# A change to a kernel

A Trainium2 kernel in Tile. Each change is traced through the code before it is run; then its result is given, and at the end why.

## The inputs

From the reference program:

~~~python
D_MODEL = 1024
BATCH = 1
SEQ = 1024
DEPTH = 1
GDN_HEAD_K = 128
GDN_HEAD_V = 128
GDN_HEADS = D_MODEL // GDN_HEAD_V
GDN_CONV = 4
GDN_CHUNK = 64
GDN_QK_DIM = GDN_HEADS * GDN_HEAD_K
GDN_V_DIM = GDN_HEADS * GDN_HEAD_V
GDN_CONV_DIM = 2 * GDN_QK_DIM + GDN_V_DIM
ATT_HEAD_DIM = 128
ATT_HEADS = D_MODEL // ATT_HEAD_DIM
ATT_KV_HEADS = 2
ATT_Q_DIM = ATT_HEADS * ATT_HEAD_DIM
ATT_KV_DIM = ATT_KV_HEADS * ATT_HEAD_DIM
IDX_HEADS = 8
IDX_DIM = 64
TOPK_MAX = 256
Q_BLOCK = 128
ROPE_THETA = 500000.0
ROPE_FRACTION = 4
D_FF = 4 * D_MODEL
EPS = 1e-6
IN_SPLITS = (GDN_CONV_DIM, GDN_V_DIM, GDN_HEADS, GDN_HEADS,
             ATT_Q_DIM, ATT_KV_DIM, ATT_KV_DIM,
             IDX_HEADS * IDX_DIM, IDX_DIM, IDX_HEADS,
             D_MODEL, D_MODEL)
IN_PROJ_DIM = (GDN_CONV_DIM + GDN_V_DIM + 2 * GDN_HEADS + ATT_Q_DIM + 2 * ATT_KV_DIM
               + IDX_HEADS * IDX_DIM + IDX_DIM + IDX_HEADS + 2 * D_MODEL)
kernel_name = "hybrid_gdn_dsa_gated_merge"
def setup_inputs(seed: int = 0) -> dict:
    key = jax.random.key(seed)
    ks = jax.random.split(key, 14)
    f32 = jnp.float32
    def gain(k, n):
        return 1.0 + 0.02 * jax.random.normal(k, (DEPTH, n), f32)
    x = jax.random.normal(ks[0], (BATCH, SEQ, D_MODEL), f32)
    norm_mix_g = gain(ks[1], D_MODEL)
    w_in = jax.random.normal(ks[2], (DEPTH, D_MODEL, IN_PROJ_DIM), f32) * D_MODEL ** -0.5
    conv_w = jax.random.normal(ks[3], (DEPTH, GDN_CONV, GDN_CONV_DIM), f32) * GDN_CONV ** -0.5
    a_log = jnp.log(jax.random.uniform(ks[4], (DEPTH, GDN_HEADS), f32, 1.0, 16.0))
    dt = jnp.exp(jax.random.uniform(ks[5], (DEPTH, GDN_HEADS), f32, math.log(1e-3), math.log(1e-1)))
    dt_bias = dt + jnp.log(-jnp.expm1(-dt))
    gdn_norm_g = gain(ks[6], GDN_HEAD_V)
    q_norm_g = gain(ks[7], ATT_HEAD_DIM)
    k_norm_g = gain(ks[8], ATT_HEAD_DIM)
    w_out = jax.random.normal(ks[9], (DEPTH, D_MODEL, D_MODEL), f32) * D_MODEL ** -0.5
    norm_mlp_g = gain(ks[10], D_MODEL)
    w_mlp_up = jax.random.normal(ks[11], (DEPTH, D_MODEL, D_FF), f32) * D_MODEL ** -0.5
    w_mlp_down = jax.random.normal(ks[12], (DEPTH, D_FF, D_MODEL), f32) * D_FF ** -0.5
    return {"x": x, "norm_mix_g": norm_mix_g, "w_in": w_in, "conv_w": conv_w,
            "a_log": a_log, "dt_bias": dt_bias, "gdn_norm_g": gdn_norm_g,
            "q_norm_g": q_norm_g, "k_norm_g": k_norm_g, "w_out": w_out,
            "norm_mlp_g": norm_mlp_g, "w_mlp_up": w_mlp_up, "w_mlp_down": w_mlp_down}
def setup_inputs(seed=0):
    import zlib
    import numpy as np
    out = dict(_drawn_inputs(seed))
    spreads = {}
    factors = {'norm_mix_g': 3.883,
     'gdn_norm_g': 8.0,
     'q_norm_g': 8.0,
     'k_norm_g': 8.0,
     'norm_mlp_g': 11.997}
    for name, (base, spread) in spreads.items():
        noise = np.random.default_rng([zlib.crc32(name.encode()), seed]).standard_normal(out[name].shape)
        drawn = base * np.exp(spread * noise) if base else spread * noise
        out[name] = __import__('jax').numpy.asarray(drawn.astype(out[name].dtype))
    for name, factor in factors.items():
        out[name] = (out[name] * factor).astype(out[name].dtype)
    return out
~~~

## The kernel

This version passes the check below. Parts that the changes do not touch are left out, as marked.

~~~python
import math
from contextlib import ExitStack
import numpy as np
import concourse.bass as bass
import concourse.tile as tile
from concourse import mybir
F32 = mybir.dt.float32
F32R = mybir.dt.float32r
BF16 = mybir.dt.bfloat16
F16 = mybir.dt.float16
I32 = mybir.dt.int32
AF = mybir.ActivationFunctionType
OP = mybir.AluOpType
# ... lines 14 to 16 left out
P = 128
S = 1024
D = 1024
NB = S // P
# ... lines 21 to 28 left out
LOW = -1.0e38
# ... lines 30 to 43 left out
def body(tc, a, out, dbg=None):
    nc = tc.nc
    ctx = ExitStack()
    V, A, G, PE, SY = nc.vector, nc.scalar, nc.gpsimd, nc.tensor, nc.sync
    def pool(name, bufs=1, side=None, space=None):
        kw = {}
        if space is not None:
            kw["space"] = space
        elif side is not None:
            kw["side"] = side
        if space is not DRAM:
            kw["reuse_waits"] = "tile"
        es = ExitStack()
        p = es.enter_context(tc.tile_pool(name=name, bufs=bufs, **kw))
        return p, es
    def dump(name, ap):
        if dbg and name in dbg:
            SY.dma_start(dbg[name], ap)
    w_in = a["w_in"][0]
    w_out = a["w_out"][0]
    w_up = a["w_mlp_up"][0]
    w_down = a["w_mlp_down"][0]
    x = a["x"][0]
    out = out[0]
    padl, padl_es = pool("padl", side="left")
    ones32 = padl.tile([P, 32], F32, name="padl")
    G.memset(ones32, 1.0)
    cst, cst_es = pool("cst", side="left")
    dr, dr_es = pool("dr", space=DRAM)
    htp, ht_es = pool("htp", side="left")
    mkp, mk_es = pool("mkp", side="left")
    scp, sc_es = pool("scp", side="left")
    w8, w8_es = pool("w8", side="right")
    ix, ix_es = pool("ix", side="right")
    pd, pd_es = pool("pd", bufs=2, space=PSUM)
    p1, p1_es = pool("p1", bufs=2, space=PSUM)
    ps_, ps_es = pool("ps_", bufs=2, space=PSUM)
    def slot(i, shape, dt):
        return w8.tile(shape, dt, name=f"w{i}")
    wv = Weave(tc)
    V_, A_, G_, PE_, SY_ = (wv.engine(e, n) for e, n in ((V, "V"), (A, "A"), (G, "G"), (PE, "PE"), (SY, "SY")))
    def rsq_w(pl, dst, src, n, tag, apart=True):
        t = pl.tile([P, max(n, 4)], F32, name=tag + "t")[:, :n]
        V_.tensor_scalar(dst.bitcast(I32), src.bitcast(I32), -0.5, float(0x5F3759DF), op0=OP.mult, op1=OP.add)
        for _ in range(3):
            if apart:
                yield
            V_.scalar_tensor_tensor(t, dst, -0.5, src, op0=OP.mult, op1=OP.mult)
            if apart:
                yield
            V_.tensor_tensor(t, t, dst, op=OP.mult)
            if apart:
                yield
            V_.scalar_tensor_tensor(dst, t, 1.5, dst, op0=OP.add, op1=OP.mult)
# ... lines 98 to 133 left out
    def load(u):
        if u == 0:
            raws[u] = ix.tile([P, KT, P], F32, name="iq", bufs=2)
            G_.memset(raws[u][:, :, 88:], 0.0)
# ... lines 138 to 141 left out
    def loads():
        G_.memset(ones, 1.0)
        for sign in (1, -1):
            G_.affine_select(ident, ident if sign < 0 else ones, pattern=[[-sign, P]], compare_op=OP.is_ge, fill=0.0,
# ... lines 146 to 207 left out
    def turn_raw():
        rks.extend([scores[qb][:, o:o + HALF] for qb, o in ((7, 0), (7, HALF), (6, 0), (5, 0), (4, 0), (3, 0))])
# ... lines 210 to 224 left out
        yield ("rk", 1)
# ... lines 226 to 231 left out
    def raw_out(k, ps):
# ... lines 233 to 238 left out
        wv.done("rk", k)
    def norm1(half):
        bs = slice(half * 4, half * 4 + 4)
        for tb in (4, 6, 7, 5) if half else range(4):
# ... lines 243 to 247 left out
            if tb in (3, 5):
                junk = ix.tile([P, S], F32, name="ikl")
                V_.tensor_tensor_reduce(out=junk, in0=xs[tb], in1=xs[tb], op0=OP.mult, op1=OP.add, scale=1.0,
                                        scalar=0.0, accum_out=nss[:, tb:tb + 1])
                continue
            junk = scp.tile([P, S], BF16, name="tkeq")
            A_.activation(junk, xs[tb], AF.Square, accum_out=nss[:, tb:tb + 1])
# ... lines 255 to 258 left out
        yield from rsq_w(cst, nr[:, bs], nms[:, bs], 4, "n2", apart=False)
# ... lines 260 to 271 left out
        wv.t = t
# ... lines 273 to 291 left out
    def weights(us):
        for u in us:
# ... lines 294 to 309 left out
            for js in ((0, 1),) if u == 1 else [(j,) for j in range(KT // kn)]:
# ... lines 311 to 318 left out
                for j in js:
                    hi, lo, src = sp[j]
                    eng, nm = (G_, "G") if 0 else (V_, "V")
# ... lines 322 to 388 left out
    def dense():
        jobs = [(0, 0), (1, 0), (0, 1), (1, 1), (1, 2)]
        jobs += [(2, t) for t in range(3)] + [(3, 0)] + [(u, t) for u in (5, 6) for t in range(4)]
        for u, t2 in jobs:
            if u in WIDE:
                yield from wide_dense()
                continue
            nm = units[u][0]
            if u == 0 and t2 == 0:
# ... lines 398 to 401 left out
                for k in range(KT):
                    yield ("rk", k)
# ... lines 404 to 477 left out
    def misc_post():
# ... lines 479 to 493 left out
        yield from rope(ix, ikv, ropeI, NB, 0, 1, 8, "ri", V_)
# ... lines 495 to 547 left out
        V_.tensor_copy(c64(gc), pg[:, 0, :64])
        V_.tensor_copy(c64(gx).rearrange("p (h b) -> p b h", h=H), pg[:, 0, :64].rearrange("p (b h) -> p b h", h=H))
        V_.tensor_scalar(c64(ngc), pg[:, 0, :64], -1.0, None, op0=OP.mult)
        A_.activation(c64(egl), pg[:, 1, :64], AF.Exp)
        yield
        V_.tensor_tensor(c64(egd), pg[:, 1, :64], c64(gc), op=OP.subtract)
        A_.activation(eg, gc, AF.Exp)
        yield
        A_.activation(egd, egd, AF.Exp)
        pg = p1.tile([P, 4, P], F32, name="tp")
        PE_.transpose(pg[:64, 0, :], c64(gx), ident)
        yield
        gr = ix.tile([64, P], F32, name="gt")
# ... lines 561 to 568 stand in the diff
        for p in range(3):
            if u or p:
                yield ("iqw", u - (p == 0), (p - 1) % 3)
            qs = ix.tile([P, 2, 4, P], F32R, name="iqs", bufs=1)
            s_ = slice(2 * p, 2 * p + 2)
            A_.activation(qs[:, :, :, 0:64], q[:, s_], AF.Copy)
            yield
            V_.tensor_tensor(qs[:, :, :, 64:128], q[:, s_], qs[:, :, :, 0:64].bitcast(F32), op=OP.subtract)
            yield
            f = qs.bitcast(F32).rearrange("p b h k -> p (b h k)")
            t = ix.tile([P, S], F32, name="iqn")
            for half in range(2):
                hs = slice(half * HALF, (half + 1) * HALF)
# ... lines 582 to 598 left out
    def iq_post(u, out):
        q = out.rearrange("p b (h d) -> p b h d", h=4)
        yield ("pout", u + 1, 2)
        yield from rope(ix, q, ropeI, 6, 2, 4, 8, "rq", V_)
# ... lines 603 to 607 left out
        def flush(n):
            while len(pend) > n:
                qb, hd, rl, n_ = pend.pop(0)
                sc = iw[:, qb, hd:hd + 1]
                if hd == 0:
                    V_.tensor_scalar(scores[qb], rl[:, :n_], sc, None, op0=OP.mult)
                else:
                    V_.scalar_tensor_tensor(scores[qb], rl[:, :n_], sc, scores[qb], op0=OP.mult, op1=OP.add)
                if hd == 7:
                    G_.affine_select(scores[qb][:, n_ - P:], scores[qb][:, n_ - P:], pattern=[[-1, P]],
                                     compare_op=OP.is_ge, fill=LOW, base=0, channel_multiplier=1)
                    wv.done("scores", qb)
        for qb in range(2, NB):
# ... lines 621 to 640 left out
    def proj_post(ready, key, nm, t, b0, nb, nh):
# ... lines 642 to 646 left out
        if nm != "av":
# ... lines 648 to 651 left out
            for b in range(nb):
                yield "A"
                for hh in range(nh):
                    junk = ix.tile([P, P], BF16, name="hj")
                    A_.activation(junk, v[:, b, hh, :], AF.Square, accum_out=ss[:, b, hh:hh + 1])
# ... lines 657 to 662 left out
            yield from rsq_w(ix, rf, sf, 16, "hr")
# ... lines 664 to 666 left out
            G_.tensor_tensor(g, g, gain[:, None, :].to_broadcast([P, 16, P]), op=OP.mult)
            yield from rope(ix, v, ropeA, nb, b0, nh, 16, "ra", G_)
        yield
        SY_.dma_start(dst, t)
        wv.done("put", *key)
        yield
        wv.done("stored", *key)
    MK = dr.tile([NB, P, S], BF16, name="MK")
    masks = {qb: scores[qb].bitcast(BF16)[:, :(qb + 1) * P] for qb in range(2, NB)}
    thr = scp.tile([P, 6], F32, name="thr")
    cand = scp.tile([P, 6], F32, name="cand")
    cnt = scp.tile([P, 6], F32, name="cnt")
    tmp = scp.tile([P, 6], I32, name="tki")
    def search(cs, acts):
# ... lines 681 to 693 stand in the diff
                                     op0=OP.is_ge, op1=OP.add, accum_out=cnt[:, qb - 2:qb - 1])
                lim, ok, fail = float(TOPK), OP.is_ge, OP.is_lt
            else:
                for qb in acts:
                    yield "A"
                    junk = scp.tile([P, S], F16, name="tkcm")
                    A_.activation(junk, full[qb], AF.Sign, scale=-1.0, bias=cand[:, qb - 2:qb - 1],
                                  accum_out=cnt[:, qb - 2:qb - 1])
                lim, ok, fail = float(S - 2 * TOPK), OP.is_le, OP.is_gt
            yield
            ci, ti = cand[:, cs].bitcast(I32), tmp[:, cs]
            if bit == 31:
                V_.tensor_scalar(thr[:, cs].bitcast(I32), cnt[:, cs], lim, -1.0, op0=ok, op1=OP.add)
# ... lines 707 to 715 left out
        if first_:
            wv.done("search", 0)
            return
        for qb in acts:
            wv.add(8, above(qb))
    def above(act):
        cs = slice(act - 2, act - 1)
        nxt = scp.tile([P, 2], F32, name="nxt", bufs=2)
# ... lines 724 to 727 left out
        V_.tensor_scalar(junk[:, :n], scores[act], thr[:, cs], None, op0=OP.is_gt, op1=OP.add, accum_out=cnt[:, cs])
        for p_, c0 in enumerate((0, HALF)):
# ... lines 730 to 732 left out
            V_.tensor_scalar(big[:, :c1 - c0], scores[act][:, c0:c1], thr[:, cs], BIG, op0=OP.is_le, op1=OP.mult)
            V_.tensor_tensor_reduce(out=big[:, :c1 - c0], in0=scores[act][:, c0:c1], in1=big[:, :c1 - c0],
                                    op0=OP.add, op1=OP.min, scale=1.0, scalar=BIG, accum_out=nxt[:, p_:p_ + 1])
        yield
        V_.tensor_tensor(nxt[:, 0:1], nxt[:, 0:1], nxt[:, 1:2], op=OP.min)
        tm, ti, ni = tmp[:, cs], thr[:, cs].bitcast(I32), nxt[:, 0:1].bitcast(I32)
        V_.tensor_scalar(tm, cnt[:, cs], float(TOPK), -1.0, op0=OP.is_ge, op1=OP.mult)
        yield
        V_.tensor_tensor(ni, ni, ti, op=OP.bitwise_xor)
        yield
        V_.tensor_tensor(ni, ni, tm, op=OP.bitwise_and)
        yield
        V_.tensor_tensor(ti, ti, ni, op=OP.bitwise_xor)
        yield
# ... lines 747 to 752 stand in the diff
        for qb in range(2, NB):
            yield "V"
            junk = scp.tile([P, S], F16, name="tkeq")
            V_.tensor_scalar(junk[:, :(qb + 1) * P], scores[qb], thr[:, qb - 2:qb - 1], None,
                             op0=OP.is_gt, op1=OP.add, accum_out=cnt[:, qb - 2:qb - 1])
        yield
        V_.tensor_scalar(need, cnt, -1.0, float(TOPK), op0=OP.mult, op1=OP.add)
        for qb in range(2, NB):
            n = (qb + 1) * P
            th = thr[:, qb - 2:qb - 1]
            eq = scp.tile([P, S], F16, name="tkeq")
            cum = scp.tile([P, S], F16, name="tkcm")
            yield "V"
            V_.tensor_scalar(eq[:, :n], scores[qb], th, None, op0=OP.is_equal)
# ... lines 767 to 772 left out
            V_.scalar_tensor_tensor(eq[:, :n], scores[qb], th, cum[:, :n], op0=OP.is_gt, op1=OP.add)
# ... lines 774 to 777 left out
        for qb in range(2):
            m = scp.tile([P, 2, P], BF16, name="tkcm")
            G_.memset(m[:, 0, :], 0.0)
            G_.affine_select(m[:, 1, :], m[:, 0, :], pattern=[[-1, P]], compare_op=OP.is_ge, fill=NEG, base=0,
                             channel_multiplier=1)
            yield
            SY_.dma_start(MK[qb, :, :(qb + 1) * P], m[:, 1 - qb:, :])
        wv.done("masks")
    wv.add(0, loads())
    wv.add(0, gain())
    wv.add(0, weights(range(1, 2)))
    wv.add(2, vectors())
    wv.add(9, warm())
    for half in range(2):
        wv.add(half, norm1(half))
    wv.add(0, turn_raw())
    wv.add(1, weights(range(1)))
    wv.add(1, weights(range(2, 3)))
# ... lines 796 to 802 stand in the diff
    SG = [dr.tile([4, P, S], F32, name=f"SG_{g}") for g in range(2)]
    ZA = [dr.tile([NB, 4, 32, 32], F32, name=f"ZA{h}") for h in range(H)]
    ZU = [dr.tile([NB * 4, 8, 4, 32], F32, name=f"ZU{h}") for h in range(H)]
    TO = [dr.tile([S, P], F32, name=f"TO{h}") for h in range(H - 1)]
    TD = {(h, c): dr.tile([S, P], F32, name=f"TD{c}{h}") for h in range(H) for c in "kqv"}
    blk = lambda t, b: t[:, b * P:(b + 1) * P]
    st = [dict() for _ in range(H)]
    gunits = [(0, "k"), (0, "q"), (0, "v"), (1, "k")]
    for h in range(H):
        gunits += [(g, c) for g, c in ((h + 1, "q"), (h + 2, "k"), (h, "z"), (h + 1, "v"), (h, "a")) if g < H]
        if h == 0:
            gunits += [(g, "b") for g in range(EARLY)]
    gunits += [(h, "b") for h in range(EARLY, H)]
# ... lines 816 to 869 left out
    def gate(u):
# ... lines 871 to 875 left out
        for half in range(2):
            hs = slice(half * HALF, (half + 1) * HALF)
# ... lines 878 to 892 left out
    def conv(u):
        h, c = gunits[u]
        ct = ctile[c] + h
        yield ("gp",)
# ... lines 897 to 900 left out
        G_.memset(cu[:, 0:3], 0.0)
# ... lines 902 to 915 left out
        o = (gq if c == "v" else gp).tile([P, S], F32, name={"k": "kt", "q": "qt", "v": "t4"}[c],
# ... lines 917 to 934 left out
    def by_tokens(h, c, o, t, u):
        for half in range(2):
            hs = slice(half * HALF, (half + 1) * HALF)
# ... lines 938 to 952 left out
    def keys(h):
# ... lines 954 to 958 left out
        es = gp.tile([P, NB, P], F32, name="es", bufs=3)
        am = gq.tile([P, NB, P], F32, name="am", bufs=2)
        um = slot(3, [P, NB, P], F32) if h % 3 == 2 else gp.tile([P, NB, P], F32, name="um", bufs=2)
# ... lines 962 to 973 left out
        for half in range(2):
            hs = slice(half * 4, half * 4 + 4)
            yield tt.ready
            ps, slot_ = tt.get()
            for i in range(4):
                b = half * 4 + i
                PE_.matmul(ps[:, i, :], blk(kt, b), blk(kt, b), start=True, stop=True)
            yield
            V_.tensor_tensor(am[:, hs, :], ps, es[:, hs, :], op=OP.mult)
            tt.free(slot_)
        rk = gp.tile([P, NB], F32, name="rk", bufs=2)
        ke = gp.tile([P, NB], F32, name="ke", bufs=2)
        yield ("kss", h)
        V_.tensor_scalar(ke, st[h]["kss"], 4 * EPS, None, op0=OP.add)
        yield
        yield from rsq_w(gp, rk, ke, NB, "rk")
        ck = gp.tile([P, NB], F32, name="ck", bufs=2)
        av = gp.tile([P, NB], F32, name="av", bufs=3)
        nb_ = gp.tile([P, NB], F32, name="nb", bufs=3)
        yield
        V_.tensor_tensor(av, rk, beta[:, :, h], op=OP.mult)
        yield
        V_.tensor_tensor(ck, rk, av, op=OP.mult)
        V_.tensor_scalar(av, av, 0.5, None, op0=OP.mult)
        yield
        V_.scalar_tensor_tensor(nb_, ck, -1.0, eg[:, :, h], op0=OP.mult, op1=OP.mult)
        V_.tensor_tensor(am, am, ck[:, :, None].to_broadcast([P, NB, P]), op=OP.mult)
        for half in range(2):
            hs = slice(half * 4, half * 4 + 4)
            G_.affine_select(es[:, hs, :], es[:, hs, :], pattern=[[0, 4], [1, P]], compare_op=OP.is_ge,
                             fill=0.0, base=0, channel_multiplier=-1)
# ... lines 1005 to 1020 left out
        for j in range(31):
            w, m = j // 4 + 1, 31 - j
            G_.tensor_tensor(stmp[:, :w, :m], sx[:, :w, j:j + 1].to_broadcast([P, w, m]),
                             sa[:, j + 1:, j][:, None, :].to_broadcast([P, w, m]), op=OP.mult)
            G_.tensor_tensor(sx[:, :w, j + 1:], sx[:, :w, j + 1:], stmp[:, :w, :m], op=OP.subtract)
# ... lines 1026 to 1028 left out
        G_.memset(um, 0.0)
# ... lines 1030 to 1036 left out
    def squares(h, c):
# ... lines 1038 to 1043 left out
        t, slot_ = ot.get()
# ... lines 1045 to 1047 left out
        ss = st[h][c + "ss"] = gp.tile([P, NB], F32, name=c + "ss", bufs=2 if c == "k" else 3)
        for b in range(NB):
            A_.activation(blk(t, b), blk(t, b), AF.Square, accum_out=ss[:, b:b + 1])
# ... lines 1051 to 1054 left out
    def decayed(h):
# ... lines 1056 to 1058 left out
        kd = gp.tile([P, NB, P], F32, name="kd", bufs=2)
# ... lines 1060 to 1068 left out
    def turn_attention():
        yield ("scan", 0)
        todo = [("k", b) for b in range(0, NB, 2)] + [(g, qb) for qb in (0, 7, 1, 6, 2, 3, 5, 4) for g in range(2)]
        for w, b in todo:
            yield ot.ready
            t, slot_ = ot.get()
# ... lines 1075 to 1090 left out
    def join(h):
# ... lines 1092 to 1102 left out
        for b in range(NB):
            for p_ in range(2):
                lo_, hi_, c_ = slice(64 * p_, 64 * p_ + 32), slice(64 * p_ + 32, 64 * p_ + 64), 64 * p_ + 32 * (b % 2)
# ... lines 1106 to 1108 left out
        for p_ in range(2):
            for e in range(2):
                lo_, c_ = slice(64 * p_, 64 * p_ + 32), 64 * p_ + 32 * e
# ... lines 1112 to 1114 left out
        for b in range(NB):
            for p_ in range(2):
                lo_ = slice(64 * p_, 64 * p_ + 32)
# ... lines 1118 to 1123 left out
        for p_ in range(2):
            lo_, hi_ = slice(64 * p_, 64 * p_ + 32), slice(64 * p_ + 32, 64 * p_ + 64)
# ... lines 1126 to 1149 left out
    def queries(h):
# ... lines 1151 to 1155 left out
        for half in range(2):
            hs = slice(half * 4, half * 4 + 4)
            yield tt.ready
            ps, slot_ = tt.get()
# ... lines 1160 to 1167 left out
    def values(h):
# ... lines 1169 to 1171 left out
        vv = gp.tile([P, NB, P], F32, name="vv", bufs=2)
# ... lines 1173 to 1183 left out
    def scan(h):
# ... lines 1185 to 1192 left out
        oss = gp.tile([P, NB], F32, name="oss", bufs=2)
        d["oss"] = oss
        sta = None
        for b in range(NB):
            p_o = po.tile([P, 2, P], F32, name="oo")
            if b:
# ... lines 1199 to 1202 left out
                r = gp.tile([P, P], F32, name="sr", bufs=1)
                V_.scalar_tensor_tensor(r, p_ks, nb_[:, b:b + 1], vv[:, b, :], op0=OP.mult, op1=OP.add)
                qs = gp.tile([P, P], F32, name="sqs", bufs=1)
# ... lines 1206 to 1212 left out
            vn = gp.tile([P, P], F32, name="svn", bufs=2)
# ... lines 1214 to 1220 left out
            if b < NB - 1:
                sn = gp.tile([P, P], F32, name="sst", bufs=2)
# ... lines 1223 to 1232 left out
            junk = gp.tile([P, P], BF16, name="gj")
            A_.activation(junk, oo[:, b, :], AF.Square, accum_out=oss[:, b:b + 1])
        wv.done("scan", h)
        wv.add(4, output(h))
    def output(h):
        yield ("gate", (h, "a"))
        yield ("qss", h)
        if h:
            yield ("out", h - 1)
        oss, qss, oo, og = (st[h][k] for k in ("oss", "qss", "vv", "kt"))
        fo = gp.tile([P, NB], F32, name="fo", bufs=2)
        fe = gp.tile([P, NB], F32, name="fe", bufs=2)
        V_.tensor_scalar(fe, qss, 4 * EPS, 128 * EPS, op0=OP.add, op1=OP.mult)
        yield
        V_.scalar_tensor_tensor(fe, oss, 1.0 / P, fe, op0=OP.mult, op1=OP.add)
        yield
        yield from rsq_w(gp, fo, fe, NB, "fo")
        yield
        V_.tensor_tensor(oo, oo, fo[:, :, None].to_broadcast([P, NB, P]), op=OP.mult)
        yield
        if h < H - 1:
            of = oo.rearrange("p b c -> p (b c)")
            yield ot.ready
            og, slot_ = ot.get()
            for half in range(2):
                hs = slice(half * HALF, (half + 1) * HALF)
                yield "V"
                V_.transpose(og[:, hs], of[:, hs])
            yield
            dst = TO[h].rearrange("(y i) (r j) -> r i y j", i=32, r=4)
            for r in range(4):
                SY_.dma_start(dst[r], og[32 * r:32 * r + 32].rearrange("p (y j) -> p y j", j=32))
            yield
# ... lines 1266 to 1269 left out
            for half in range(2):
                hs = slice(half * HALF, (half + 1) * HALF)
# ... lines 1272 to 1274 left out
            og = of
        else:
            for half in range(2):
                yield tt.ready
                ps, slot_ = tt.get()
                for i in range(4):
                    PE_.transpose(ps[:, i, :], oo[:, half * 4 + i, :], ident)
                yield
                hs = slice(half * HALF, (half + 1) * HALF)
                V_.scalar_tensor_tensor(og[:, hs], ps.rearrange("p a b -> p (a b)"), g025, zzs[h][:, hs],
                                        op0=OP.mult, op1=OP.mult)
                tt.free(slot_)
                yield
# ... lines 1288 to 1294 stand in the diff
    for u in (6, 5):
        wv.run(until=("put", u))
    ps_es.close()
    p1_es.close()
    ix_es.close()
    tp, tp_es = pool("tp", side="right")
    gp, gp_es = pool("gp", side="right")
    gq, gq_es = pool("gq", side="right")
    pt, pt_es = pool("pt", space=PSUM)
    tt = Ring(pt, [P, 4, P], "tt", 2)
    ot = Ring(gp, [P, S], "ot", 2)
# ... lines 1306 to 1312 stand in the diff
    wv.run(until=("at", 1, 4))
    for c in "kqv":
        wv.run(until=("turned", c, H - 1))
    for es in (gq_es, sc_es, mk_es):
        es.close()
    pB, pB_es = pool("pB", side="left")
    last = len(gunits) - 1
    kTh = [pB.tile([P, S], F32R, name=f"kTh{g}") for g in range(2)]
    kTl = [pB.tile([P, S], F32R, name=f"kTl{g}") for g in range(2)]
    vh = [pB.tile([P, NB, P], F32R, name="vh0"), None]
    vl = [pB.tile([P, NB, P], F32R, name="vl0"), None]
    ATT = [(qb, g) for qb in (0, 7, 1, 6, 2, 3, 5, 4) for g in range(2)]
    first = 1 - ATT[-1][0] // 4
# ... lines 1326 to 1328 left out
    def kprep():
        yield ("out", H - 2)
        for g in range(2):
# ... lines 1332 to 1334 left out
            for half in range(2):
                hs = slice(half * HALF, (half + 1) * HALF)
# ... lines 1337 to 1341 left out
        yield from vprep(0)
    def vprep(g):
# ... lines 1344 to 1346 left out
        for half in range(2):
            bs = slice(half * 4, half * 4 + 4)
# ... lines 1349 to 1356 left out
        for idx, (qb, g) in enumerate(ATT):
# ... lines 1358 to 1371 left out
    def loadm():
        for idx, (qb, g) in enumerate(ATT):
# ... lines 1374 to 1377 left out
            ts = slice(qb * P, (qb + 1) * P)
# ... lines 1379 to 1391 left out
    def wout_weights():
        free = [("scan", 5), ("V", 1), ("w", last), ("out", H - 1), ("dense", last - 1), ("dense", last - 1)]
        stage = []
        for k in range(KT):
            yield free[k] if k < 6 else ("dense", last)
            stage.append(slot(xslot[k], [P, D], F32))
            SY_.dma_start(stage[k], w_out[k * P:(k + 1) * P, :])
        for k in range(KT):
            wo_ = halves(hpair(f"hh{k}")), halves(hpair(f"hl{k}"))
            for c in range(2):
                cs = slice(c * HALF, (c + 1) * HALF)
                woh[k, c], wol[k, c] = wo_[0][c], wo_[1][c]
                A_.activation(woh[k, c], stage[k][:, cs], AF.Copy)
                yield
                (V_, G_)[c].tensor_tensor(wol[k, c], stage[k][:, cs], woh[k, c].bitcast(F32), op=OP.subtract)
            wv.done("wosplit", k)
    def score():
        npr = 0
        for idx, (qb, g) in enumerate(ATT):
# ... lines 1411 to 1420 left out
            for i in range(4):
# ... lines 1422 to 1427 left out
                for c, (c0, c1) in enumerate(cuts):
                    yield ss.ready
                    s_, slot_ = ss.get()
# ... lines 1431 to 1437 left out
    def reduce(idx, i, c, slot_, s_, pi, mx, c0, c1, end):
        qb, g = ATT[idx]
# ... lines 1440 to 1442 left out
        V_.tensor_tensor_reduce(out=pi[:, c0:c1], in0=s_[:, :c1 - c0], in1=lds["m", qb][:, c0:c1], op0=OP.add,
                                op1=OP.min, scale=-P ** -0.5, scalar=mx[:, 0:1] if c else BIG, accum_out=mx[:, c:c + 1])
# ... lines 1445 to 1454 left out
        A_.activation(pi[:, :n], pi[:, :n], AF.Exp, scale=-1.0, bias=mx[:, c:c + 1], accum_out=nm[:, 1:2])
# ... lines 1456 to 1465 left out
    def values_out():
        for idx, (qb, g) in enumerate(ATT):
# ... lines 1468 to 1474 left out
            for kb in range(qb + 2):
                if kb <= qb:
                    yield ptr.ready
                    ps, slot_ = ptr.get()
# ... lines 1479 to 1504 left out
    def merge(idx, o_):
# ... lines 1506 to 1511 left out
        G_.tensor_tensor(t, t, m1, op=OP.add)
# ... lines 1513 to 1516 left out
        mh, ml = mm[:, 0], mm[:, 1]
        A_.activation(mh, t, AF.Copy)
        yield
        G_.tensor_tensor(ml, t, mh.bitcast(F32), op=OP.subtract)
        lds["mm", idx] = mh, ml
# ... lines 1522 to 1524 left out
    def wout():
        yield ("drained", last, 1)
        for idx, (qb, g) in enumerate(ATT):
            yield ("mm", idx)
            mh, ml = lds["mm", idx]
# ... lines 1530 to 1533 left out
            for j in range(4):
                k = 4 * g + j
                yield ("wosplit", k)
                for c in range(2):
                    for l, r in ((mh, woh), (mh, wol), (ml, woh)):
                        PE_.matmul(pw[c], l[:, j, :], r[k, c], start=k == 0 and l is mh and r is woh,
# ... lines 1540 to 1545 left out
    def residual(qb, pw):
        yield ("x", qb)
        yield 0.2
        for c in range(2):
            cs = slice(c * HALF, (c + 1) * HALF)
# ... lines 1551 to 1556 left out
        wv.t = t
        junk = tp.tile([P, D], BF16, name="th", bufs=2)
        A_.activation(junk, x1[qb], AF.Square, accum_out=nss[:, qb:qb + 1])
# ... lines 1560 to 1570 left out
    def roots(tbs, apart=False):
        for tb in tbs:
            yield ("ss", tb)
        bs = slice(tbs[0], tbs[-1] + 1, max(1, tbs[-1] - tbs[0]))
        V_.tensor_scalar(nms[:, bs], nss[:, bs], 1.0 / D, EPS, op0=OP.mult, op1=OP.add)
        yield from rsq_w(cst, nr[:, bs], nms[:, bs], len(tbs), "n2", apart=apart)
        yield
    def norms():
        qbs = [qb for qb, g in ATT if g]
        for n, grp in enumerate((qbs[0:2], qbs[2:4], qbs[4:6], qbs[6:7])):
            yield from roots(sorted(grp), apart=n < 2)
# ... lines 1582 to 1596 left out
    def norm2():
        for tb in range(first * 4, first * 4 + 4):
            yield ("scaled", tb)
        for c in range(2):
            ys = [x1[first * 4 + i][:, c * HALF:(c + 1) * HALF] for i in range(4)]
            for k in range(4 * c, 4 * c + 4):
                ring = (ss, ptr)[k % 2]
                yield ring.ready
                ps, slot_ = ring.get()
# ... lines 1606 to 1625 left out
    def early_columns():
# ... lines 1627 to 1630 left out
        for m in (0, 2):
# ... lines 1632 to 1637 left out
            for k in range(4):
# ... lines 1639 to 1644 left out
                ps, slot_ = ring.get()
# ... lines 1646 to 1652 left out
            yield "V"
            t4 = part(first, 1)[j]
            V_.tensor_tensor(t4, t4, y22[j], op=OP.subtract)
        yield
        wv.done("early", 4)
    def early_rounded(m, k, ps, ring, slot_):
        cs = slice(min(EARLIER) % 4 * P, (max(EARLIER) % 4 + 1) * P)
        hi, lo = (t[:, cs] for t in comb[m, k])
        yield 0.2
        yield "A"
        A_.activation(hi, ps[:, cs], AF.Copy)
        yield
        yield "V"
# ... lines 1666 to 1672 stand in the diff
    wv.run(until=("V", 0))
    for es in (pj_es, po_es, pc_es, pt_es, gp_es):
        es.close()
    pM, pM_es = pool("pM", side="right")
    pA, pA_es = pool("pA", side="right")
    pS, pS_es = pool("pS", space=PSUM)
    ss = Ring(pS, [P, HALF], "s", 2)
    pT, pT_es = pool("pT", space=PSUM)
    ptr = Ring(pT, [P, HALF], "pt", 2)
    pO, pO_es = pool("pO", bufs=2, space=PSUM)
    vh[1] = pA.tile([P, NB, P], F32R, name="vh1")
    vl[1] = pA.tile([P, NB, P], F32R, name="vl1")
    wv.add(1, vprep(1))
    wv.add(4, score())
    wv.add(2, norms())
    wv.add(0, loadm())
    wv.add(0, loadx())
    wv.add(1, wout_weights())
    wv.add(3, values_out())
    wv.add(9, wout())
    wv.run(until=("scored",))
    wv.shared = True
    wv.run(until=("smax", NA - 1))
    pB_es.close()
    h2p, h2_es = pool("h2", side="left")
    mq, mq_es = pool("mq", side="left")
    for j in range(4):
        th, tl = (h2p.tile([P, 2, HALF], F32R, name=f"{n}{j}") for n in ("ha", "la"))
# ... lines 1701 to 1707 stand in the diff
    wv.add(2, early_columns())
    NP = FF // (2 * P)
    tok = lambda t: t ^ first
    mp = None
    def mslot(i, shape, dt=F32):
        return (mq if i < 3 else pM if i > 16 else mp).tile(shape, dt, name=f"m{i}")
    UP = ("p1", "p2", "p3", "p6", "p7", "p5", "p4")
    SEQ = [(q, p) for q in range(4) for p in UP[:2]]
    SEQ += [(q, p) for p in UP[2:5] for q in range(3)] + [(q, p) for q in range(3) for p in UP[5:]]
    SEQ += [(3, p) for p in UP[2:]] + [(q, p) for q in range(4, NP) for p in UP]
    NSEQ = len(SEQ)
    OS = (2, 10, 11, 12, 13)
    OR = len(OS)
# ... lines 1721 to 1747 left out
    def up_sums(q, t):
# ... lines 1749 to 1756 left out
        for dst, x_, y, op, need, key in ((a21, a21, a22, OP.add, None, "s1"), (a11, a21, a11, OP.subtract, "p1", "s2"),
# ... lines 1758 to 1760 left out
            yield "G"
            G_.tensor_tensor(dst, x_, y, op=op)
# ... lines 1763 to 1788 left out
    def norm2b():
        tb = ATT[-1][0]
        i, r = tb % 4, nr[:, tb:tb + 1]
        yield from roots([tb])
# ... lines 1793 to 1814 left out
    def last_columns(m, i, row):
        yield ss.ready
        ps, slot_ = ss.get()
# ... lines 1818 to 1831 left out
    def columns(m, rows):
# ... lines 1833 to 1837 left out
        for k in range(4):
            ring = (ss, ptr)[k % 2]
            yield ring.ready
            ps, slot_ = ring.get()
# ... lines 1842 to 1885 left out
    def evacuated(i, q, p, ps):
# ... lines 1887 to 1921 left out
        for x_, o in {"p2": ((c11, (0, 0)),), "p5": ((u, (1, 0)), (w, (1, 1))), "p4": ((v, (0, 1)),)}.get(p, ()):
            wv.add(2, squared(q, x_, o))
    def squared(q, x_, o):
# ... lines 1925 to 1928 left out
        yield from stored_hidden(q, o)
# ... lines 1930 to 1940 left out
        at = {(0, 0): 1, (0, 1): 2, (1, 0): 0, (1, 1): 3}
# ... lines 1942 to 2018 left out
    def split(kind, m, src, name):
# ... lines 2020 to 2027 left out
        {"V": V_, "G": G_}[name].tensor_tensor(lo, src, hi.bitcast(F32), op=OP.subtract)
# ... lines 2029 to 2031 left out
    def hidden_ops():
        for m in range(len(UNITS)):
            yield ("a", m)
            yield from split("s", m, araw[m], "V")
            wv.done("aread", m)
    def down_ops():
        for m, (g, p, u) in enumerate(UNITS):
            k, c = ((0, 0), (1, 0), (0, 1), (1, 0), (0, 1), (0, 0), (1, 1))[p]
            yield ("b", g, k, c, u) if p in (0, 1, 6) else ("tsum", g, (3, 4, 1, 2)[p - 2], u)
            yield from split("t", m, braw[g, k, c, u], "V" if m % 2 or m + 4 >= len(UNITS) else "G")
# ... lines 2042 to 2058 left out
    def banks(n):
        return [pO.tile([P, HALF], F32, name="o") if i < 2 else pd.tile([P, HALF], F32, name="dd") for i in range(4)]             if n % 2 else [(ptr, ss)[i // 2].get()[0] for i in range(4)]
# ... lines 2061 to 2082 left out
    def down(g):
        U = GROUPS[g][1] // 2
        for i_, p in enumerate(ORDER[g]):
# ... lines 2086 to 2090 left out
            for tbs in ((0, 1), (2,), (3,)) if end else (range(4),):
                for u in range(U):
# ... lines 2093 to 2096 left out
                    for j in range(2):
                        for tb in tbs:
                            ts = slice(tb * P, (tb + 1) * P)
# ... lines 2100 to 2111 left out
    def added(n, tb, ps, g, p):
        yield 0.2
        ends = {5: (1, 1), 1: (0, 0), 3: (1, 0), 6: (0, 1)}.get(p) if g == NG - 1 else None
# ... lines 2115 to 2123 left out
        wv.done("bk", n, tb)
        if ends == (1, 1):
            turned(tb)
    def mlp():
        yield ("wout",)
        for n in range(NSEQ):
            yield from product(n)
        for g in range(NG):
            yield from down(g)
    ATT2 = [ATT[2 * j][0] for j in range(NB)]
    wv.add(0, up_loads())
    wv.add(1, up_ops())
    wv.add(9, mlp())
# ... lines 2137 to 2143 stand in the diff
    wv.add(2, basis())
    wv.add(0, x_loads())
    wv.add(1, a_loads())
    wv.add(1, hidden_ops())
    wv.add(0, down_loads())
    wv.add(5, down_ops())
    for g in range(NG):
        wv.add(4, down_sums(g))
# ... lines 2152 to 2172 stand in the diff
        self.chains.append([prio, len(self.chains), gen, self.now, None, self.now])
    def done(self, *key):
        self.ev[key] = self.now
    def issue(self, name, ins, dur, lat, port=False):
        prev = self.last.get(name)
        if prev is not None:
            self.tc.add_manual_dep(ins.ins, prev, mybir.DependencyInfo(
                mybir.DependencyClass.NoSync, mybir.DependencyReason.DATA), reason="order")
        self.last[name] = ins.ins.name
        start = max(self.busy.get(name, 0.0), self.now)
        if port and self.shared:
            self.port = [i for i in self.port if i[1] > self.now]
            for a, b in self.port:
                if start + dur <= a:
                    break
                start = max(start, b)
            self.port = sorted(self.port + [(start, start + dur)])
        end = start + dur
        self.busy[name] = end
        if name == "PE":
            self.now = end
        self.t = max(self.t, end + lat)
        return ins
    def transfer(self, name, ins):
        sides = [x[0].ap for x in (ins.ins.outs, ins.ins.ins)]
        n = math.prod(c for _, c in sides[0])
        run = max(1, min(ap[-1][1] if ap[-1][0] == 1 else 1 for ap in sides))
        work = n / run / 16 * (15 + 4 * run / 20.5) / 1e3
        begin = max(max(self.busy.get(name, 0.0), self.now) + 1.45, self.server)
        self.server = begin + 0.7 * work
        self.landed = begin + work
        start = max(self.busy.get(name, 0.0), self.now)
        return self.issue(name, ins, 0.42, max(0.0, self.landed - start - 0.42))
    def run(self, until=None):
        while self.chains and (until is None or until not in self.ev):
            best, soon = None, None
            for c in self.chains:
# ... lines 2210 to 2218 left out
                elif c[4] is not None:
                    free = self.busy.get(c[4], 0.0)
                    c[3] = max(c[3], free)
                    if not self.shared or free <= self.now + 1e-6:
# ... lines 2223 to 2244 left out
class Ring:
    def __init__(self, pool, shape, name, bufs):
        self.pool, self.shape, self.name, self.bufs, self.n, self.freed = pool, shape, name, bufs, 0, set()
    def ready(self):
        return self.n < self.bufs or self.n - self.bufs in self.freed
    def get(self):
        self.n += 1
        return self.pool.tile(self.shape, F32, name=self.name, bufs=self.bufs), self.n - 1
    def free(self, i):
        self.freed.add(i)
class _Ordered:
    def __init__(self, wv, eng, name):
        self.wv, self.eng, self.name = wv, eng, name
    def port(self, op, args, kw):
        if self.name == "G":
            return op != "memset"
        ins = [t for t in args[1:] if hasattr(t, "shape")] + [kw[k] for k in ("in0", "in1") if k in kw]
        if op in ("tensor_tensor", "scalar_tensor_tensor", "tensor_tensor_reduce"):
            return sum(t.space != PSUM for t in ins if t.shape[1:] != (1,)) > 1
        return op in ("tensor_scalar", "tensor_copy") and ins[0].space != PSUM and "accum_out" not in kw
# ... lines 2265 to 2271 stand in the diff
            n = 1
            for d in o.shape[1:]:
                n *= d
# ... lines 2275 to 2295 stand in the diff
    i = np.arange(P)
    c["c_triu"] = (i[:, None] <= i[None, :]).astype(np.float32)
    fa = [float.fromhex(s) for s in (
        "0x1.0p+0", "0x1.c2ef76p-2", "0x1.8d275ep-3", "0x1.5dc95ap-4", "0x1.341190p-5", "0x1.0f5386p-6",
        "0x1.ddee9cp-8", "0x1.a4ee40p-9", "0x1.72ba44p-10", "0x1.46831ap-11", "0x1.1f91f0p-12",
        "0x1.fa8b84p-14", "0x1.be2188p-15", "0x1.88ec22p-16", "0x1.5a0f4ep-17", "0x1.30c94ep-18")]
    def table(f):
        ang = np.arange(S, dtype=np.float32)[:, None] * np.array(f, np.float32)[None, :]
        cs, sn = np.cos(ang), np.sin(ang)
        t = np.stack([np.concatenate([cs, cs], 1), np.concatenate([-sn, sn], 1)]).astype(np.float32)
        return np.ascontiguousarray(t.reshape(2, NB, P, -1).transpose(2, 0, 1, 3))
    c["c_ropea"] = table(fa)
    c["c_ropei"] = table(fa[::2])
    xi = np.zeros((4, 32, 8, 32), np.float32)
    for r in range(4):
        for k in range(8):
            xi[r, :, k, 4 * k + r] = 1.0
    c["c_xinit"] = xi.reshape(P, 8, 32)
    return c
_INS = ["x", "norm_mix_g", "w_in", "conv_w", "a_log", "dt_bias", "gdn_norm_g", "q_norm_g", "k_norm_g",
        "w_out", "norm_mlp_g", "w_mlp_up", "w_mlp_down"]
# ... lines 2317 to 2323 stand in the diff
    for n, v in host.items():
        v = np.ascontiguousarray(v)
        arrays[f"in_{n}_dram"] = v
        aps[n] = nc.dram_tensor(f"in_{n}_dram", v.shape, mybir.dt.from_np(v.dtype), kind="ExternalInput").ap()
    o = nc.dram_tensor("out_0_dram", (1, S, D), F32, kind="ExternalOutput").ap()
    with tile.TileContext(nc, schedule_with_timeline_sim=True) as tc:
        body(tc, aps, o)
    r = run_bass_kernel_spmd(nc, [arrays], core_ids=[0])
    return r.results[0]["out_0_dram"]
~~~

## The check

Each version is built for the chip and then run in the instruction-level simulator with its race detector on. The run must end, and the outputs must be finite and agree with the reference within bounds. A version can fail by a data race, a semaphore race, a deadlock, NaN or inf, wrong values, a read of memory that it has not written, or a refusal by the build. The simulator fills memory that was never written with NaN and refuses most reads of bytes that still belong to an earlier tile. Tile gives a tile its slot at its first write; tiles of one tag take their slots in the order in which the code first writes them, while other ready work may be reordered; a deadlock over slots is found when the kernel is built.

## Change 1, to the kernel above

~~~diff
--- before.py
+++ after.py
@@ -561,8 +561,11 @@
         V_.tensor_copy(gr, pg[:64, 0, :])
         yield
         SY_.dma_start(GC.rearrange("h (b p) -> (h b) p", p=P), gr)
-    full = {qb: mkp.tile([P, S if qb > 5 else (qb + 1) * P], F32, name=f"sc{qb}") for qb in range(2, NB)}
+    full = {qb: mkp.tile([P, S if qb > 6 else (qb + 1) * P], F32, name=f"sc{qb}") for qb in (2, 3, 4, 7)}
+    s56 = mkp.tile([P, 15 * P], F32, name="sc6")
+    full[6], full[5] = s56[:, :S], s56[:, 7 * P:]
     scores = {qb: t[:, :(qb + 1) * P] for qb, t in full.items()}
+    scores[5] = s56[:, 9 * P:]
     QI = {(u, p): dr.tile([S, P], F32, name=f"QI{u}{p}") for u in range(2) for p in range(3)}
     iqts = {}
     def iq_turn(u, q):
@@ -681,13 +684,13 @@
         first_ = not acts
         if first_:
             V_.memset(cand, 0.0)
-            G_.memset(full[6][:, 7 * P:], LOW)
-        for qb in acts or (5,):
+            G_.memset(s56[:, 7 * P:9 * P], LOW)
+        for qb in acts or (4,):
             yield ("scores", qb)
         for bit in range(31, -1, -1):
             yield
             if first_:
-                for qb in range(2, 6):
+                for qb in range(2, 5):
                     yield "V"
                     junk = scp.tile([P, S], F16, name="tkeq")
                     V_.tensor_scalar(junk[:, :(qb + 1) * P], scores[qb], cand[:, qb - 2:qb - 1], None,
@@ -747,6 +750,7 @@
         wv.done("search", act)
     def select():
         yield ("search", 0)
+        yield ("search", 5)
         yield ("search", 6)
         yield ("search", 7)
         need = scp.tile([P, 6], F32, name="need")
@@ -796,7 +800,7 @@
     wv.add(1, wide_weights())
     wv.add(1, weights(range(5, len(units))))
     wv.add(9, dense())
-    for c in ((slice(0, 4), ()), (slice(4, 6), (6, 7))):
+    for c in ((slice(0, 3), ()), (slice(3, 6), (5, 6, 7))):
         wv.add(8, search(*c))
     wv.add(8, select())
     M1 = [dr.tile([4, P, S], F32, name=f"M1_{g}") for g in range(2)]
@@ -1288,7 +1292,6 @@
         SY_.dma_start(M1[h // 4][h % 4], og)
         yield
         wv.done("out", h)
-    wv.estimates("i")
     wv.add(1, gweights())
     wv.add(9, gdense())
     wv.add(8, turn_attention())
@@ -1306,7 +1309,6 @@
     pc, pc_es = pool("pc", bufs=2, space=PSUM)
     po, po_es = pool("po", bufs=1, space=PSUM)
     pj_, pj_es = pool("pj", bufs=1, space=PSUM)
-    wv.estimates("g")
     wv.done("gp")
     wv.run(until=("join", H - 1))
     wv.run(until=("masks",))
@@ -1666,7 +1668,6 @@
         V_.tensor_tensor(lo, ps[:, cs], hi.bitcast(F32), op=OP.subtract)
         ring.free(slot_)
     EARLIER = sorted(qb for qb, g in ATT[:-1] if not g and qb // 4 != first and qb != ATT[-1][0])
-    wv.estimates("a")
     wv.add(1, kprep())
     wv.add(0, loadq())
     wv.run(until=("out", H - 1))
@@ -1701,7 +1702,6 @@
         for i in range(2):
             h2h[2 * j + i, first], h2l[2 * j + i, first] = th[:, i, :], tl[:, i, :]
     wv.run(until=("pv", NA - 2))
-    wv.estimates("u")
     wv.add(8, norm2())
     for tb in EARLIER[::-1]:
         wv.add(2, early(tb))
@@ -2137,7 +2137,6 @@
     wv.run(until=("pv", NA - 1))
     wv.run(until=("mm", NA - 1))
     pA_es.close()
-    wv.estimates("m")
     mp, mp_es = pool("mp", side="right")
     wv.done("mp")
     wv.add(-1, norm2b())
@@ -2152,21 +2151,12 @@
     wv.run()
     for es in (pO_es, pT_es, pS_es, pd_es, mp_es, pM_es, tp_es, w8_es, mq_es, h2_es, ht_es, dr_es, cst_es, padl_es):
         es.close()
-COST = {"r": 0.417, "r0": 2.5, "r1": 13.4, "t": 0.835, "f": 1.67, "plat": 0.25, "a0": 0.13, "a1": 1200.0, "alat": 0.15, "v0": 0.07, "v1": 960.0, "vlat": 0.12, "g0": 0.33, "g1": 476.0, "glat": 0.2, "h0": 0.15, "h1": 1000.0}
-STAGES = {
-    "i": {"r": 0.41326, "r0": 2.54562, "r1": 13.18244, "t": 0.82214, "f": 1.67201, "plat": 0.25219, "a0": 0.12966, "a1": 1168.29105, "alat": 0.1426, "v0": 0.07115, "v1": 957.01575, "vlat": 0.11884, "g0": 0.30886, "g1": 460.30667, "glat": 0.20131, "h0": 0.14948, "h1": 1010.34563},
-    "g": {"r": 0.40417, "r0": 2.4992, "r1": 13.65329, "t": 0.79053, "f": 1.6142, "plat": 0.24542, "a0": 0.12276, "a1": 1189.70108, "alat": 0.14597, "v0": 0.07127, "v1": 969.32323, "vlat": 0.12364, "g0": 0.33944, "g1": 475.40729, "glat": 0.19816, "h0": 0.15085, "h1": 995.4624},
-    "u": {"r": 0.41288, "r0": 2.4688, "r1": 13.46252, "t": 0.85131, "f": 1.6739, "plat": 0.2436, "a0": 0.13402, "a1": 1173.84684, "alat": 0.14938, "v0": 0.06786, "v1": 957.15156, "vlat": 0.11966, "g0": 0.35388, "g1": 466.07658, "glat": 0.19935, "h0": 0.14608, "h1": 1047.0238},
-    "m": {"r": 0.42375, "r0": 2.5223, "r1": 12.11164, "t": 0.81482, "f": 1.62785, "plat": 0.23731, "a0": 0.12284, "a1": 1174.16974, "alat": 0.15722, "v0": 0.07315, "v1": 922.31325, "vlat": 0.11484, "g0": 0.32471, "g1": 487.51367, "glat": 0.19991, "h0": 0.14517, "h1": 1010.05349},
-}
 class Weave:
     def __init__(self, tc):
         self.tc, self.now, self.idle, self.t = tc, 0.0, 0.0, 0.0
         self.busy, self.last, self.ev, self.chains = {}, {}, {}, []
-        self.shared, self.port, self.cost = False, [], dict(COST)
+        self.shared, self.port = False, []
         self.server, self.landed = 0.0, 0.0
-    def estimates(self, stage):
-        self.cost = {**COST, **STAGES.get(stage, {})}
     def engine(self, eng, name):
         return _Ordered(self, eng, name)
     def add(self, prio, gen):
@@ -2265,7 +2255,6 @@
     def __getattr__(self, op):
         f = getattr(self.eng, op)
         name, wv = self.name, self.wv
-        c = wv.cost
         def call(*args, **kw):
             ins = f(*args, **kw)
             o = args[0] if args else kw["out"]
@@ -2275,21 +2264,19 @@
             if name == "PE":
                 fast = op == "matmul" and args[1].dtype == F32R
                 if op == "matmul" and not fast and "tile_position" not in kw:
-                    return wv.issue(name, ins, (n * c["f"] + 5) / 1e3, c["plat"])
+                    return wv.issue(name, ins, (n * 1.67 + 5) / 1e3, 0.25)
                 if op == "matmul" and "tile_position" in kw:
-                    return wv.issue(name, ins, 0.03 if n <= 64 else 0.11, c["plat"])
-                return wv.issue(name, ins, (n * c["r" if fast else "t"] + c["r1" if wv.shared else "r0"]) / 1e3,
-                                c["plat"])
+                    return wv.issue(name, ins, 0.03 if n <= 64 else 0.11, 0.25)
+                return wv.issue(name, ins, (n * (0.417 if fast else 0.835) + (13.4 if wv.shared else 2.5)) / 1e3, 0.25)
             if name == "SY":
                 return wv.transfer(name, ins)
             if name == "A":
-                return wv.issue(name, ins, c["a0"] + n / c["a1"] + (0.1 if "accum_out" in kw else 0), c["alat"])
+                return wv.issue(name, ins, 0.13 + n / 1200 + (0.1 if "accum_out" in kw else 0), 0.15)
             if name == "V":
-                return wv.issue(name, ins, (0.17 if n < 16 and wv.shared else c["v0"]) + n / c["v1"], c["vlat"],
-                                self.port(op, args, kw))
+                return wv.issue(name, ins, (0.17 if n < 16 and wv.shared else 0.07) + n / 960, 0.12, self.port(op, args, kw))
             if op == "tensor_tensor":
-                return wv.issue(name, ins, c["g0"] + n / c["g1"], c["glat"], True)
-            return wv.issue(name, ins, c["h0"] + n / c["h1"], c["glat"])
+                return wv.issue(name, ins, 0.33 + n / 476, 0.2, True)
+            return wv.issue(name, ins, 0.15 + n / 1000, 0.2)
         return call
 def constants():
     c = {}
@@ -2317,7 +2304,7 @@
 def kernel(**inputs):
     import concourse.bacc as bacc
     from concourse.bass_utils import run_bass_kernel_spmd
-    nc = bacc.Bacc("TRN2", target_bir_lowering=False, num_devices=1, dynamic_dma_scratch_size=1024)
+    nc = bacc.Bacc("TRN2", target_bir_lowering=False, num_devices=1, dynamic_dma_scratch_size=512)
     arrays, aps = {}, {}
     host = {n: inputs[n] for n in _INS}
     host.update(constants())
~~~

### Trace

**Step 1. The hunks in order.**
- Score tiles: sc2, sc3, sc4 and sc7 stay separate. sc5 and sc6 become one tile `s56`, [128, 1920] F32, tag sc6. `full[6]`, `full[5]` and `scores[5]` are views of it.
- `search`: the LOW memset now covers `s56[:, 7 * P:9 * P]`. The Vector search waits on block 4 and loops over `range(2, 5)`.
- `select` gains `yield ("search", 5)`.
- The searches become `(slice(0, 3), ())` and `(slice(3, 6), (5, 6, 7))`.
- Seven calls of `wv.estimates`, the `COST` and `STAGES` tables, `self.cost` and `c = wv.cost` go, and `issue` gets literal durations. This touches issue order only.
- `dynamic_dma_scratch_size` goes from 1024 to 512.

**Step 2. Do the views of s56 overlap wrongly?**
`full[6]` is columns 0 to 1023, and `scores[6]` is its first 7·128 = 896. `full[5]` is `s56[:, 7 * P:]`, columns 896 to 1919, which is 1024 wide. The comprehension first gives `scores[5]` columns 896 to 1663. The next line replaces that with `s56[:, 9 * P:]`, columns 1152 to 1919, which is 768 = 6·128 wide.

The two score ranges are disjoint, 0–895 and 1152–1919. Columns 896–1151 are padding: block 6 reads 896–1023 and block 5 reads all 256. The memset writes exactly 896–1151.

Raw staging in `turn_raw` takes `scores[6][:, 0:512]` and `scores[5][:, 0:512]`, which are columns 0–511 and 1152–1663. Neither meets the padding. `masks` is built after the override, so block 5's mask uses the right view.

**Step 3. Is every byte of `full[5]` written before ScalarE reads it?**
The Vector search emits its memsets before its first yield. The other search passes `yield ("scores", qb)` for 5, 6 and 7 in turn. `flush` issues blocks in order through `pend.pop(0)`, and its `affine_select` closes each one with `wv.done("scores", qb)`. Data dependencies on s56 then order the reads. `cand` is cleared over all six columns. The wait on block 4 covers 2 and 3 for the same FIFO reason.

**Step 4. Is the count for block 5 right?**
The Sign accumulation over `full[5]` sees 1024 elements, 256 of them the LOW padding. The limit is `float(S - 2 * TOPK)` with S = 1024, so the width agrees. Columns 3, 4 and 5 of `cand`, `cnt` and `thr` match `qb - 2` for 5, 6 and 7. A tie contributes 0, which is why `above` repairs the threshold afterwards, and block 5 gets an `above` too. `select` waits for all three results. The values hold up. Lines 707 to 715 and 730 to 732 are left out.

**Step 5. Do three `above` chains fit the buffers they use?**
At the end of the search, `for qb in acts: wv.add(8, above(qb))` now adds three chains at one moment and one priority: a for 5, b for 6, c for 7. Each makes `nxt = scp.tile([P, 2], F32, name="nxt", bufs=2)`. The tag has two slots, and the passing version had two chains.

In one chain, the first write of `nxt` is the `accum_out=nxt[:, p_:p_ + 1]` of the reduce. Then come a yield, the min on `nxt`, a yield, the xor on `ni`, a yield, the and on `ni`, a yield, and `V_.tensor_tensor(ti, ti, ni, op=OP.bitwise_xor)`. That final xor is the last read of `nxt`. All of these run on VectorE.

**Step 6. Is chain c's first write emitted after chain a's last read?**
Each added chain is ready at `self.now`. After a's reduces, its bare `yield` puts a back until its result has landed; `issue` sets `self.t = max(self.t, end + lat)` with 0.12 for V. Chains b and c meanwhile are still ready from their addition, or from V becoming free. Chain a has four more such waits before its last read.

By hand, a natural order is: a writes `nxt` slot 0 and yields; b writes slot 1 and yields; c writes its `nxt`, which needs one of these two slots. At that moment a's min, xors and and are not yet emitted. If a gets its min in between, it still needs three further landings, and c remains eligible. No printed line makes c wait for a: `wv.done("search", act)` of a is awaited only by `select`. Lines 724 to 727, 730 to 732 and part of `run` are left out, so the exact pick order cannot be printed.

**Step 7. Could Tile reorder itself out of this?**
`issue` records `add_manual_dep(ins.ins, prev, ...)` from each instruction to the previous one on the same engine, so VectorE keeps emission order. Chain c's reduce cannot start until one of the two slots is released. Each release follows every accessor of its `nxt`, a's or b's, including the final xor. In the order of step 6 both xors stand later on VectorE and are held behind c's reduce. The cycle is: c's reduce, a's or b's release, its xor, c's reduce. `reuse_waits="tile"` does not add a third slot. This is a slot deadlock, found when the kernel is built.

**Step 8. The remaining places.**
- Space: 1920 − (1024 + 768) = 128 columns, or 512 bytes per partition more, while the scratch setting drops by 512. The total cannot be formed. The visible DMAs are issued on `SY`; the Trainium skill's SBUF page ties that scratch to software descriptor generation, which SY transfers do not use.
- Cost removal: all `wv.estimates` calls and the `c = wv.cost` reader go together, so no name is left dangling.
- Legality: the GpSimd memset and the ScalarE Sign with a [P,1] bias are in SBUF, as those engines allow.

**Step 9. Weighing.**
The aliasing, padding and counts close in steps 2 to 4. The one open fault is the third `nxt` in a two-slot tag, with the chains interleaved on an engine whose order is fixed. It would be met at build time, before any value is computed. The doubt lies in the unseen lines of `above` and `run`, which could serialize the chains. The forecast is a deadlock over the slots of `nxt`.

Verdict before the run: it deadlocks (chance of passing: 27 in 100).

### Result

The version deadlocked.

~~~text
DeadlockException: Deadlock detected!
Tile nxt_7873 (needed by I-7922, InstCustomDveAnt from kernel.py::2259) is waiting for a slot of tag 'nxt' (without tag= or offset=, a tile's tag is its name) of pool 'scp' (bufs=2); all of that tag's slots are held by nxt_7871, nxt_7872.
Tile w2_8046 (needed by I-8047, InstDMACopy from kernel.py::2259) is waiting for a slot of tag 'w2' (without tag= or offset=, a tile's tag is its name) of pool 'w8' (bufs=1); all of that tag's slots are held by w2_7836.
If the tiles on a line above must be live at the same time, raise bufs= for their tag or give some of them another tag.
  line 2316, in kernel: with tile.TileContext(nc, schedule_with_timeline_sim=True) as tc:
~~~

## Trying a fix

Steps 5 to 7 found this fault: the message has nxt_7873, needed by I-7922, waiting while nxt_7871 and nxt_7872 hold both slots of tag nxt in scp. The w2_8046 line is likely a consequence. One six-column tile gives all three chains their own pair within a smaller padded footprint than bufs=3.

~~~diff
--- before.py
+++ after.py
@@ -681,4 +681,5 @@
     cnt = scp.tile([P, 6], F32, name="cnt")
     tmp = scp.tile([P, 6], I32, name="tki")
+    nxts = scp.tile([P, 6], F32, name="nxt")
     def search(cs, acts):
         first_ = not acts
@@ -724,5 +725,5 @@
     def above(act):
         cs = slice(act - 2, act - 1)
-        nxt = scp.tile([P, 2], F32, name="nxt", bufs=2)
+        nxt = nxts[:, 2 * (act - 5):2 * (act - 5) + 2]
         n = (act + 1) * P
         c = act - 2
~~~

Blocks 5, 6 and 7 take columns 0–1, 2–3 and 4–5 of one tile, so no chain has to wait for another's release and VectorE order closes no cycle. With padding to 32 bytes the tag shrinks from two slots to one, so it adds no space. The risks are a fault that the build had not yet reached, in the w2 slots or in the left-out lines of above, and wrong values for block 5. The patch itself brings little risk. Chance of passing: 83 in 100.

The patched version passed the check.

The pass confirms that a pair of columns for each chain ends the deadlock, and that the w2 line was a consequence. It does not test the columns apart from the change's other hunks, and the patched version was not run on a chip. The patch cures the fault for the check and adds no order between chains. It gives up only recycling of the tag: one tile serves all three chains.

## Why change 1 failed

The rule comes from the code and the message: a slot is freed only after its tile's last use, so on an engine whose order is fixed a third tile on a two-slot tag needs the last use of one of the first two to be emitted before its own first write. `issue` fixes VectorE's order, and no printed line serializes the chains. Before the change `acts` was `(6, 7)`, so the two chains filled the two slots and no third first write could wait.

On a chip. The build stops while the instructions are being ordered, so no program exists and nothing reaches a chip.

The trace in hindsight. Steps 5 to 7 decided it.

Step 1 is false in "Seven calls of `wv.estimates`": five go, "i", "g", "a", "u" and "m". Step 6 is false in "Chain a has four more such waits before its last read": after the first bare yield three remain, four in all.

The interleaving in step 6 was a guess resting on left-out lines of `above` and `run`. The message settles that the chains were not serialized. The first build stopped before the values that steps 2 to 4 argue for could be tested. The patched version passed with the views, the padding, the wider search and the smaller scratch size in place, which agrees with those steps for the check's inputs.

To carry over. When a change adds members to a loop that spawns chains, compare the number of chains that can be live at once with `bufs` of each tag they open. Then ask whether a forced engine order or a data dependency can put a waiting first write ahead of the last use that releases the slot.
